# A change to a kernel

A Trainium2 kernel in Tile. Each change is traced through the code before it is run; then its result is given, and at the end why.

## The inputs

From the reference program:

~~~python
D_MODEL = 1024
BATCH = 1
SEQ = 256
DEPTH = 2
EPS = 1e-6
MLA_HEADS = 8
MLA_Q_LORA = 256
MLA_KV_LORA = 128
MLA_NOPE = 128
MLA_ROPE = 64
MLA_V = 128
MLA_QK = MLA_NOPE + MLA_ROPE
MLA_IN = MLA_Q_LORA + MLA_KV_LORA + MLA_ROPE
ROPE_THETA = 10000.0
Q_BLOCK = 128
MLSTM_HEADS = 8
MLSTM_V = D_MODEL // MLSTM_HEADS
MLSTM_QK = MLSTM_V // 2
MLSTM_QK_TOT = MLSTM_HEADS * MLSTM_QK
MLSTM_V_TOT = MLSTM_HEADS * MLSTM_V
MLSTM_IN = 2 * MLSTM_QK_TOT + MLSTM_V_TOT + D_MODEL + 2 * MLSTM_HEADS
MLSTM_CHUNK = 64
CONV_W = 4
GATE_CAP = 15.0
D_FF = 7 * D_MODEL // 2
N_EXPERTS = 8
TOP_K = 2
N_EVEN = (DEPTH + 1) // 2
N_ODD = DEPTH // 2
kernel_name = 'hybrid_mla_mlstm_moe_trunk'
~~~

## The kernel

This version passes the check below. Parts that the changes do not touch are left out, as marked.

~~~python
from contextlib import ExitStack
from functools import partial
import numpy as np
import concourse.bass as bass
import concourse.tile as tile
from concourse import mybir
from concourse.masks import make_identity
from concourse._compat import with_exitstack
F32 = mybir.dt.float32
F32R = mybir.dt.float32r
BF16 = mybir.dt.bfloat16
I32 = mybir.dt.int32
AF = mybir.ActivationFunctionType
OP = mybir.AluOpType
AX = mybir.AxisListType
P = 128
S = 256
NT = S // P
D = 1024
KB = D // P
EPS = 1e-6
HEADS = 8
Q_LORA, KV_LORA, NOPE, ROPE, VD = 256, 128, 128, 64, 128
QK = NOPE + ROPE
MLA_IN = Q_LORA + KV_LORA + ROPE
DFF = 3584
NCH = DFF // 512
NE = 8
MASKED = -1e30
SHIFT = 1000.0
TWO_PI = 6.283185307179586
NB_RAW = 9
NB_HI = 4
NB_LO = 4
AHEAD = 3
WARM1 = 8
WARM2 = 2
FIRST = 2
SECOND = 3
T_LAG = 2
START0 = 5
START1 = 1
# ... lines 43 to 45 left out
EARLY = (4, 0, 0), (4, 0, 1), (0, 0, 0), (0, 0, 1)
def _parts_of_two_pi():
    parts, rest = [], TWO_PI
    for bits in (8, 8, 8):
        m, e = np.frexp(rest)
        piece = float(np.ldexp(np.floor(m * 2**bits), e - bits))
        parts.append(piece)
        rest -= piece
    parts.append(float(np.float32(rest)))
    return parts
@with_exitstack
def trunk(ctx: ExitStack, tc: tile.TileContext, out, rope_inv, x, positions, norm_mix, norm_ffn,
          final_norm, mla_w_in, mla_q_norm, mla_w_qb, mla_kv_norm, mla_w_kvb, mla_w_out, mlstm_w_in,
          mlstm_conv_w, mlstm_conv_b, mlstm_gate_b, mlstm_head_norm, mlstm_w_out, ffn_w_gate,
          ffn_w_up, ffn_w_down, moe_router, moe_w_gate, moe_w_up, moe_w_down):
    nc = tc.nc
    one = ctx.enter_context(tc.tile_pool(name="one", bufs=1))
    weights = ctx.enter_context(tc.tile_pool(name="weights", bufs=1))
    big = ctx.enter_context(tc.tile_pool(name="big", bufs=1))
    work = ctx.enter_context(tc.tile_pool(name="work", bufs=2))
    psum = ctx.enter_context(tc.tile_pool(name="psum", bufs=1, space=bass.MemoryType.PSUM))
    count = [0]
    def uniq(name):
        count[0] += 1
        return f"{name}_{count[0]}"
    def const(shape, dtype, name):
        return one.tile(shape, dtype, name=name, tag=name)
    def bigt(shape, dtype, name):
        return big.tile(shape, dtype, name=uniq(name), tag="big", bufs=6)
    SHARED = {"lat": "hid", "qr": "act", "rope_u": "ye_hi", "rope_v": "ye_lo", "pr": "act", "pT": "hid",
              "conv": "hid", "qks": "act", "y": "hid",
              "pack0": "hT_hi", "pack1": "hT_lo", "pack2": "ye_hi", "pos_i": "oh", "pos_f": "oh", "ang": "ohT", "turns": "ohT",
              "rows": "hT_hi", "rb": "oh", "g_rows": "oh", "nM": "ye_hi", "gr": "ohT", "Mr": "ohT"}
    def tmp(shape, dtype, name):
        tag = SHARED.get(name, name)
        return work.tile(shape, dtype, name=uniq(name), tag=tag, bufs={"act": 3, "junk": 1}.get(tag, 2))
    def ps(tag, shape, dtype=F32):
        return psum.tile(shape, dtype, name=uniq("ps_" + tag), tag=tag, bufs=4)
    def load(src, shape, key=None):
        if key in early:
            return early.pop(key)
        n = int(np.prod(shape[1:]))
        t = weights.tile([P, 2048], F32, name=uniq("raw"), tag="raw", bufs=NB_RAW)
        v = t[:, :n]
        if len(shape) == 3:
            v = v.rearrange("p (k c) -> p k c", k=shape[1])
        nc.sync.dma_start(v, src)
        return v
    early = {}
    held = []
    def load_early(src, key):
        early[key] = bigt([P] + list(src.shape[1:]), F32, "early")
        nc.gpsimd.dma_start(early[key], src)
    class Stream:
        def __init__(self):
            self.items, self.ready, self.later, self.at = [], [], [], 0
        def piece(self, src, shape, use, after=None, key=None):
            raw = []
            def get(j):
                if not raw:
                    raw.append(load(src, shape, key))
                v = raw[0]
                return split(v[:, 2 * j:2 * j + 2] if shape[1] == 4 else v[:, j])
            self.items.append((lambda: get(0), lambda w: use(0, w), None))
            self.items.append((lambda: get(1), lambda w: use(1, w), after))
        def fill(self, upto):
            while len(self.ready) < upto and self.at + len(self.ready) < len(self.items):
                self.ready.append(self.items[self.at + len(self.ready)][0]())
        def soon(self, n, f):
            self.later.append([n, f])
        def run(self):
            while self.at < len(self.items):
                self.fill(AHEAD + 1)
                _, use, after = self.items[self.at]
                use(self.ready.pop(0))
                self.at += 1
                for entry in list(self.later):
# ... lines 123 to 128 left out
    def split(v, sub=nc.vector):
        shape = list(v.shape)
        n = int(np.prod(shape[1:]))
        hi = weights.tile([P, 1024], F32R, name=uniq("whi"), tag="whi", bufs=NB_HI)[:, :n]
        lo = weights.tile([P, 1024], F32R, name=uniq("wlo"), tag="wlo", bufs=NB_LO)[:, :n]
        if len(shape) == 3:
            hi = hi.rearrange("p (k c) -> p k c", k=shape[1])
            lo = lo.rearrange("p (k c) -> p k c", k=shape[1])
        with ExitStack() as order:
            if held:
                for ins in held.pop(0):
                    order.enter_context(tc.issue_after(ins))
            nc.scalar.copy(hi, v)
            if sub:
                sub.tensor_sub(lo, v, hi.bitcast(F32))
        return hi, lo
    def mm3(o, l, r, start, stop):
        nc.tensor.matmul(o, l[0], r[0], start=start, stop=False)
        nc.tensor.matmul(o, l[0], r[1], start=False, stop=False)
        nc.tensor.matmul(o, l[1], r[0], start=False, stop=stop)
    def cols(w):
        return w.rearrange("(k p) c -> p k c", p=P)
    ident = const([P, P], F32, "ident")
    make_identity(nc, ident)
    xs = const([P, NT, D], F32, "xs")
    xv = x.rearrange("o (b p) d -> p (o b) d", p=P)
    nc.sync.dma_start(xs[:, 0], xv[:, 0])
    nc.sync.dma_start(xs[:, 1], xv[:, 1])
    PACKS = [("pack0", [(norm_mix[0:1].rearrange("l (b p) -> (l b) p", p=P), 8)]),
# ... lines 158 to 163 left out
    NCOL = 83
    COL_MIX0, COL_Q, COL_KV, COL_FFN, COL_MIX1, COL_CW, COL_CB, COL_HN = 0, 8, 10, 11, 27, 35, 67, 75
    packs = []
    def load_pack(i, queue):
        name, parts = PACKS[i]
        n = sum(rows for _, rows in parts)
        pack = tmp([n, P], F32, name)
        at_row = 0
        for src, rows in parts:
            queue.dma_start(pack[at_row:at_row + rows], src)
            at_row += rows
        packs.append((pack, n))
    load_pack(0, nc.scalar)
    pos_i = tmp([NT, P], I32, "pos_i")
    nc.gpsimd.dma_start(pos_i, positions.rearrange("o (b p) -> (o b) p", p=P))
    inv = const([P, ROPE // 2], F32, "inv")
    nc.scalar.dma_start(inv, rope_inv.to_broadcast([P, ROPE // 2]))
    raw_in = [load(cols(mla_w_in[0])[:, 4 * i:4 * i + 4], [P, 4, MLA_IN]) for i in range(2)]
    load_pack(1, nc.sync)
    raw_qb = [load(cols(mla_w_qb[0])[:, k], [P, HEADS * QK]) for k in range(2)]
    raw_kvb = load(mla_w_kvb[0], [P, HEADS * (NOPE + VD)])
    load_pack(2, nc.sync)
    gate_b = const([P, 2 * HEADS], F32, "gate_b")
    nc.gpsimd.dma_start(gate_b, mlstm_gate_b.to_broadcast([P, 2 * HEADS]))
    raw_g = const([P, KB, 2 * HEADS], F32, "raw_g")
    nc.sync.dma_start(raw_g, cols(mlstm_w_in[0])[:, :, 3072:3088])
    wr = const([P, KB, NE], F32, "wr")
    nc.sync.dma_start(wr, cols(moe_router[0]))
    filler = const([P, 512], BF16, "filler")
    nc.vector.memset(filler, 1.0)
    def keep_warm(n):
        p = ps("b", [P, 512])
        for _ in range(n):
            nc.tensor.matmul(p, filler[:, :P], filler, start=True, stop=True)
    keep_warm(START0)
    identb = const([P, P], BF16, "identb")
    nc.gpsimd.tensor_copy(identb, ident)
    maskq = const([P, 3, P], BF16, "maskq")
    masks = const([P, 3, P], BF16, "masks")
    for m, sign in ((maskq, 1), (masks, -1)):
        nc.gpsimd.memset(m, 0.0)
        for b in (0, 2):
            nc.gpsimd.affine_select(out=m[:, b], in_=m[:, b], compare_op=OP.is_ge, fill=MASKED, base=0,
                                    pattern=[[-sign, P]], channel_multiplier=sign)
    upto = const([P, P], F32, "upto")
# ... lines 209 to 213 left out
    beforeb = const([P, P], BF16, "beforeb")
# ... lines 215 to 217 left out
    onesb = const([P, P], BF16, "onesb")
    nc.gpsimd.memset(onesb, 1.0)
    slots = const([P, S], F32, "slots")
    nc.gpsimd.iota(slots, pattern=[[1, S]], base=-int(SHIFT), channel_multiplier=0,
                   allow_small_or_imprecise_dtypes=True)
    earlier = const([P, NE, NE], F32, "earlier")
# ... lines 224 to 226 left out
    R = 32 + HEADS
# ... lines 228 to 233 left out
    col = const([P, NCOL], F32, "col")
    def to_columns(i, c0):
        pack, n = packs[i]
        p = ps("b", [P, n])
        nc.tensor.transpose(p, pack, ident[:n, :n])
        nc.vector.tensor_copy(col[:, c0:c0 + n], p)
    def gain(i):
        return col[:, i:i + 1]
# ... lines 242 to 254 left out
        for _ in range(3):
# ... lines 256 to 265 left out
    def rsqrt(ssq, scales, name):
        y, steps = rsqrt_steps(ssq, scales, name)
        for step in steps:
            step()
        return y
    def square_sum(src, acc):
        junk = tmp([P, 1024], BF16, "junk")[:, :int(np.prod(src.shape[1:]))]
        nc.scalar.activation(junk, src, AF.Square, accum_out=acc)
    class Turned:
        def __init__(self, gain0):
            self.gain0, self.p = gain0, {}
        def turn(self, b, h):
            for k in range(4 * h, 4 * h + 4):
                if b == 0 and k % 2 == 0:
                    self.p[k // 2] = ps("a", [P, 2, S])
                nc.tensor.transpose(self.p[k // 2][:, k % 2, b * P:(b + 1) * P], xs[:, b, k * P:(k + 1) * P], ident)
        def parts(self, h):
            if h == 0:
                self.pair = bigt([P, KB, S], F32R, "xT_hi"), bigt([P, KB, S], F32R, "xT_lo")
            for k in (4 * h, 4 * h + 2, 4 * h + 1, 4 * h + 3):
                last = gain_split(self.pair[0][:, k:k + 1], self.pair[1][:, k:k + 1], self.p[k // 2][:, k % 2:k % 2 + 1],
                           self.gain0 + k)
            held[:] = [[(), last], [(), held[-1] if held else (), last, last]][h]
        def done(self, b, h):
            if h == 1:
                for bb in range(NT):
                    self.turn(bb, b)
                self.parts(b)
            if (b, h) == (1, 1):
                self.ssq = tmp([P, NT], F32, "turned_s")
                for bb in range(NT):
                    square_sum(xs[:, bb], self.ssq[:, bb:bb + 1])
        def rsqrt(self, name):
            return rsqrt(self.ssq, [(0, NT, D)], name)
    def gain_split(hi, lo, t, i):
        n = t.shape[1]
        for j in range(n):
            first = nc.scalar.activation(hi[:, j], t[:, j], AF.Copy, scale=gain(i + j))
            second = nc.vector.scalar_tensor_tensor(lo[:, j], t[:, j], gain(i + j), hi[:, j].bitcast(F32),
                                                    op0=OP.mult, op1=OP.subtract)
        return first.ins, second.ins
    def tok(pair, k, b):
        return pair[0][:, k, b * P:(b + 1) * P], pair[1][:, k, b * P:(b + 1) * P]
    def at(pair, *idx):
        return pair[0][idx], pair[1][idx]
    def add_to_x(p, b, h):
        nc.vector.tensor_add(xs[:, b, h * 512:(h + 1) * 512], p, xs[:, b, h * 512:(h + 1) * 512])
    def in_order():
        return tc.manual_schedule(engines={nc.tensor.engine, nc.vector.engine, nc.scalar.engine})
    class Out:
        def __init__(self, w, done=None):
            self.w, self.done = w, done
            self.acc = {(b, h): ps("b", [P, 512]) for b in range(NT) for h in range(2)}
        def rows(self, i, pair, then=None):
            raw = load(cols(self.w)[:, 2 * i:2 * i + 2], [P, 2, D])
            wps = [split(raw[:, kk]) for kk in range(2)]
            if then:
                then()
            final = i == KB // 2 - 1
            order = [(kk, h, b) for kk in range(2) for h in range(2) for b in range(NT)]
            if final:
                order.sort(key=lambda o: o[1:])
            for kk, h, b in order:
                mm3(self.acc[b, h], tok(pair, kk, b), at(wps[kk], slice(None), slice(h * 512, h * 512 + 512)),
                    i + kk == 0, final and kk == 1)
                if final and kk == 1:
                    add_to_x(self.acc[b, h], b, h)
                    if self.done:
                        self.done(b, h)
    def rope_steps(dst, src, cb, sb, n, on=nc.vector):
        H = ROPE // 2
        cb = cb[:, None, :].to_broadcast([P, n, H])
        sb = sb[:, None, :].to_broadcast([P, n, H])
        steps = []
        for half, cu, cv, op in ((slice(0, H), cb, sb, on.tensor_sub), (slice(H, ROPE), sb, cb, on.tensor_add)):
            u = tmp([P, HEADS, H], F32, "rope_u")[:, :n]
            v = tmp([P, HEADS, H], F32, "rope_v")[:, :n]
            steps += [partial(on.tensor_mul, u, src[:, :, :H], cu),
                      partial(on.tensor_mul, v, src[:, :, H:], cv),
                      partial(op, dst[:, :, half], u, v)]
        return steps
    def rope(*args):
        for f in rope_steps(*args):
            f()
# ... lines 350 to 374 left out
    for part in _parts_of_two_pi():
# ... lines 376 to 380 left out
    def step(n=1):
        for _ in range(min(n, len(steps))):
            steps.pop(0)()
    aT = bigt([P, KB, S], F32R, "xT_hi"), bigt([P, KB, S], F32R, "xT_lo")
    def x_block(k):
        gain_split(aT[0][:, k:k + 1], aT[1][:, k:k + 1], x_p[k // 2][:, k % 2:k % 2 + 1], COL_MIX0 + k)
        step(2)
# ... lines 388 to 390 left out
    def in_split(i, sub=nc.vector):
        w = split(raw_in[i // 2][:, 2 * (i % 2):2 * (i % 2) + 2], sub)
        step(2)
        return w
    def in_products(i, w, b):
        for l, r in ((0, 0), (1, 0), (0, 1)):
            for kk in range(2):
                k = 2 * i + kk
                nc.tensor.matmul(proj[b][:, :MLA_IN], aT[l][:, k, b * P:(b + 1) * P], w[r][:, kk],
                                 start=k + l + r == 0, stop=k == KB - 1 and r == 1)
    def q_split(k, half, sub=nc.vector):
        return split(raw_qb[k][:, half * 4 * QK:(half + 1) * 4 * QK], sub)
    QSUB = nc.gpsimd, nc.gpsimd
# ... lines 404 to 426 left out
    def lat_squares(b):
        square_sum(proj[b][:, :Q_LORA], ssq[:, b:b + 1])
        square_sum(proj[b][:, Q_LORA:Q_LORA + KV_LORA], ssq[:, NT + b:NT + b + 1])
# ... lines 430 to 458 left out
    def lat_block(k):
        gain_split(cT_hi[:, k:k + 1], cT_lo[:, k:k + 1], lat_p[k % 2][:, k // 2:k // 2 + 1], COL_Q + k)
# ... lines 461 to 467 left out
    def q_rotary(wq4, b):
        p = ps("a", [P, 4, ROPE])
        for k in range(2):
            mm3(p, tok(cT, k, b), at(wq4[k], slice(None), slice(None), slice(NOPE, QK)), k == 0, k == 1)
        return p
    def by_head(wq):
        return [tuple(w.rearrange("p (h c) -> p h c", h=4) for w in wk) for wk in wq]
    qr_first = [q_rotary(by_head(wq_first), b) for b in range(NT)]
    rows = tmp([P, 2, S], F32, "rows")
# ... lines 477 to 490 left out
    def rotary_key():
        kr_p = ps("b", [P, S])
        for b in range(NT):
            kr = tmp([P, 2, ROPE], F32, "kr")
            cx = tmp([P, 2, ROPE // 2], F32, "cx")
            for i, table in enumerate((cos, sin)):
                nc.vector.tensor_scalar(cx[:, i], table[:, b], rx[:, b:b + 1], None, op0=OP.mult)
            rope(kr, lats[b][:, 384:].rearrange("p (n c) -> p n c", n=2), cx[:, 0], cx[:, 1], 2)
            nc.tensor.transpose(kr_p[:, b * P:(b + 1) * P], kr, ident)
        nc.scalar.copy(krT[:ROPE, 0], kr_p[:ROPE])
        nc.scalar.copy(krT[ROPE:, 1], kr_p[ROPE:])
    vt = bigt([P, NT, D], F32, "vt")
    probs, outs = [], []
    def attend(h, pr, q, k):
# ... lines 505 to 519 left out
        for b in range(NT):
            blk = slice(b, 2 * b + 1)
            nc.vector.tensor_scalar(pr[:, blk], pr[:, blk], sm[:, b:b + 1], None, op0=OP.mult)
    def heads_out(h2):
        o = ps("a", [P, 2, S])
        for j in range(2):
# ... lines 526 to 538 left out
    for half in range(2):
# ... lines 540 to 570 left out
        for b in range(NT):
            t = ps("a", [P, 2, P])
            for j in range(2):
                nc.tensor.transpose(t[:, j], qrs[b][:, 2 * j:2 * j + 2], ident)
            nc.scalar.copy(qrT[:, 2 * half:2 * half + 2, b * P:(b + 1) * P], t)
        pr4 = bigt([P, 4, 3, P], F32, "pr")
        for h in range(hs, hs + 4):
            if half and h % 2 == 0:
                outs.append(heads_out(h // 2 - 2))
            probs.append(pr4[:, h - hs])
            attend(h, probs[h], qT[:, h - hs], kT[:, h - hs])
    x_ffn = Turned(COL_FFN)
    out_mla = Out(mla_w_out[0], x_ffn.done)
    for h2 in range(HEADS // 2):
        if h2 >= 2:
            outs.append(heads_out(h2))
        if h2:
            out_mla.rows(h2 - 1, outs[h2 - 1])
    with in_order():
        out_mla.rows(HEADS // 2 - 1, outs[-1])
    class Chunk:
        def __init__(self, aT, r, nb, wg, wu, wd, c, down, before):
            self.nb, self.wd, self.c, self.down = nb, wd, c, down
            self.hid = []
            act = []
            for which, w in enumerate((wg, wu)):
                p = [ps("a", [P, 512]) for _ in range(nb)]
                for i in range(2):
                    raw = load(cols(w)[:, 4 * i:4 * i + 4, c * 512:(c + 1) * 512], [P, 4, 512])
                    for k2 in range(2):
                        wp = split(raw[:, 2 * k2:2 * k2 + 2])
                        for b in range(nb):
                            for kk in range(2):
                                k = 4 * i + 2 * k2 + kk
                                mm3(p[b], tok(aT, k, b), at(wp, slice(None), kk), k == 0, k == KB - 1)
                for b in range(nb):
                    if which == 0:
                        a = tmp([P, 512], F32, "act")
                        nc.scalar.activation(a, p[b], AF.Silu, scale=r[:, b:b + 1])
                        act.append(a)
                    else:
                        hid = tmp([P, 512], F32, "hid")
                        nc.vector.scalar_tensor_tensor(hid, p[b], r[:, b:b + 1], act[b], op0=OP.mult, op1=OP.mult)
                        self.hid.append(hid)
                if which == 0 and before:
                    before.transposed()
        def transposed(self, tags=("hT_hi", "hT_lo")):
            self.parts = parts = []
            for b in range(self.nb):
                t = ps("a", [P, 4, P])
                for j in range(4):
                    nc.tensor.transpose(t[:, j], self.hid[b][:, j * P:(j + 1) * P], ident)
                hi = tmp([P, 4, P], F32R, tags[0])
                lo = tmp([P, 4, P], F32R, tags[1])
                nc.scalar.copy(hi, t)
                nc.vector.tensor_sub(lo, t, hi.bitcast(F32))
                parts.append((hi, lo))
        def finish(self, i):
            k = 4 * self.c + 2 * i
            raw = load(cols(self.wd)[:, k:k + 2], [P, 2, D])
            self.down(self.c, i, self.parts, [split(raw[:, kk]) for kk in range(2)])
# ... lines 632 to 635 left out
    def dense_down(c, i, parts, wps):
# ... lines 637 to 640 left out
        for kk, h, b in order:
            first = c == 0 and i + kk == 0
            if first:
                acc_ffn[b, h] = ps("b", [P, 512])
            mm3(acc_ffn[b, h], at(parts[b], slice(None), 2 * i + kk),
                at(wps[kk], slice(None), slice(h * 512, h * 512 + 512)), first, final and kk == 1)
            if final and kk == 1:
                add_to_x(acc_ffn[b, h], b, h)
                x_mix.done(b, h)
    last = None
    for c in range(NCH):
        ch = Chunk(aT, r, NT, ffn_w_gate[0], ffn_w_up[0], ffn_w_down[0], c, dense_down, last)
        if last:
            last.finish(0)
            if c == NCH - 1:
                ch.transposed(("ye_hi", "ye_lo"))
            last.finish(1)
        last = ch
    last.finish(0)
    with in_order():
        last.finish(1)
    aT = x_mix.pair
    w1 = mlstm_w_in[0]
    wg = weights.tile([P, KB, 2, 2 * HEADS], F32R, name=uniq("whi"), tag="whi", bufs=NB_HI)
    nc.scalar.copy(wg[:, :, 0], raw_g)
    nc.vector.tensor_sub(wg[:, :, 1], raw_g, wg[:, :, 0].bitcast(F32))
    qk = bigt([P, KB, S], F32, "qk")
    def by_channel(piece):
        p2 = [ps("a", [P, 2, S]) for _ in range(2)]
        for i in range(2):
            raw = load(cols(w1)[:, 4 * i:4 * i + 4, piece * 512:(piece + 1) * 512], [P, 4, 512])
            for k2 in range(2):
                wp = split(raw[:, 2 * k2:2 * k2 + 2])
                for j in range(4):
                    for kk in range(2):
                        k = 4 * i + 2 * k2 + kk
                        mm3(p2[j // 2][:, j % 2], at(wp, slice(None), kk, slice(j * P, (j + 1) * P)),
                            at(aT, slice(None), k), k == 0 and j % 2 == 0, k == KB - 1 and j % 2 == 1)
        return p2
    def convolved(c, p):
        src = tmp([P, S], F32, "qks")
        nc.vector.tensor_mul(src, p, rb)
        cv = tmp([P, S], F32, "conv")
        nc.scalar.activation(cv, src, AF.Identity, scale=gain(COL_CW + 3 * 8 + c), bias=gain(COL_CB + c))
        on = nc.vector
        for d in range(1, 4):
            on.scalar_tensor_tensor(cv[:, d:], src[:, :S - d], gain(COL_CW + (3 - d) * 8 + c), cv[:, d:],
                                    op0=OP.mult, op1=OP.add)
        nc.scalar.activation(qk[:, c], cv, AF.Silu)
    pq = by_channel(0)
    rx = x_mix.rsqrt("mix1")
    rb_p = ps("b", [P, S])
    for b in range(NT):
        nc.tensor.matmul(rb_p[:, b * P:(b + 1) * P], rx[:, b:b + 1].to_broadcast([P, P]), ident, start=True, stop=True)
    rb = tmp([P, S], F32, "rb")
    nc.scalar.copy(rb, rb_p)
    G = 2 * HEADS
    rows_p = ps("b", [2 * G, S])
    for k in range(KB):
        for n in range(2):
            nc.tensor.matmul(rows_p, wg[:, k].rearrange("p a c -> p (a c)"), aT[n][:, k],
                             start=k + n == 0, stop=k == KB - 1 and n == 1)
    g_rows = tmp([2 * G, S], F32, "g_rows")
    nc.vector.tensor_copy(g_rows, rows_p)
    gl = const([P, NT, G], F32, "gl")
    gates_p = ps("b", [P, NT, 2, G])
# ... lines 707 to 740 left out
    for b in range(NT):
        nc.tensor.transpose(Mp[:, b], Mr[:HEADS, b * P:(b + 1) * P], ident[:HEADS, :HEADS])
    floor = const([P, NT, HEADS], F32, "floor")
    nc.vector.tensor_sub(floor, nF, Mp)
# ... lines 745 to 747 left out
    def by_token(c0):
        pv = [ps("a", [P, 512]) for _ in range(NT)]
        for i in range(2):
            raw = load(cols(w1)[:, 4 * i:4 * i + 4, c0:c0 + 512], [P, 4, 512])
            for k2 in range(2):
                wp = split(raw[:, 2 * k2:2 * k2 + 2])
                for b in range(NT):
                    for kk in range(2):
                        k = 4 * i + 2 * k2 + kk
                        mm3(pv[b], tok(aT, k, b), at(wp, slice(None), kk), k == 0, k == KB - 1)
        return pv
    vx = bigt([P, NT, HEADS, VD + 1], F32, "vx")
    nc.gpsimd.memset(vx[:, :, :, VD:], 1.0)
    for piece in range(2):
        pv = by_token(1024 + piece * 512)
        if piece == 0:
            for c in range(4):
                convolved(4 + c, pq[c // 2][:, c % 2])
        else:
            nc.scalar.activation(floor, floor, AF.Exp)
        for b in range(NT):
            nc.scalar.activation(vx[:, b, 4 * piece:4 * piece + 4, :VD], pv[b].rearrange("p (h c) -> p h c", h=4),
                                 AF.Copy, scale=rx[:, b:b + 1])
    wts = [bigt([P, 4, 3, P], F32, "wts") for _ in range(2)]
    for h in range(HEADS):
        e = ps("b", [P, 3, P])
        ef = e.rearrange("p a c -> p (a c)")
        nc.tensor.matmul(ef, identb, masks.rearrange("p a c -> p (a c)"), start=True, stop=False)
        nc.tensor.matmul(ef, pick[:, h:h + 1].to_broadcast([R, P]), nM.rearrange("p a c -> p (a c)"),
                         start=False, stop=True)
        ex = tmp([P, 3, P], F32, "pr")
# ... lines 779 to 781 left out
        part = slice((h % 2) * 64, (h % 2) * 64 + 64)
# ... lines 783 to 789 left out
    for h in range(HEADS):
# ... lines 791 to 796 left out
        nc.vector.scalar_tensor_tensor(dh, n[:, :, VD], -1.0, floor[:, :, h], op0=OP.mult, op1=OP.max)
        nc.vector.tensor_tensor(dh, n[:, :, VD], dh, op=OP.max)
        for b in range(NT):
            square_sum(n[:, b, :VD], hsq[:, 2 * h + b:2 * h + b + 1])
        hm.append(wt[:, 0:2])
        nc.vector.tensor_copy(hm[h], n[:, :, :VD])
    nc.vector.reciprocal(den, den)
# ... lines 804 to 806 left out
    nc.vector.tensor_mul(r, r, den)
    og = bigt([P, NT, D], F32, "og")
    for piece in range(2):
        pv = by_token(2048 + piece * 512)
        for b in range(NT):
            nc.scalar.activation(og[:, b, piece * 512:(piece + 1) * 512], pv[b], AF.Sigmoid, scale=rx[:, b:b + 1])
    for e, c, i in EARLY[:3]:
        load_early(cols(moe_w_down[0, e])[:, 4 * c + 2 * i:4 * c + 2 * i + 2], (e, c, i))
    xT = {}
    x_gain = bigt([P, NT, D], F32, "x_gain")
    ssq_h = const([P, 2, NT], F32, "ssq_h")
    lg = const([P, NT, NE], F32, "lg")
    lg_p = []
    gt = const([P, NT, NE, NE], F32, "gt")
    eq = const([P, NT, NE, NE], F32, "eq")
    rank = const([P, NT, NE], F32, "rank")
    sel = const([P, NT, NE], BF16, "sel")
    slot = const([P, NT, NE], F32, "slot")
    gains = []
    for h in range(2):
        gains.append(tmp([P, 512], F32, ("ye_hi", "ye_lo")[h]))
        nc.gpsimd.dma_start(gains[h], norm_ffn[1:2, h * 512:(h + 1) * 512].to_broadcast([P, 512]))
    def times_gain(b, h):
        part = slice(h * 512, (h + 1) * 512)
        nc.vector.tensor_mul(x_gain[:, b, part], xs[:, b, part], gains[h])
    def square(b, h):
        square_sum(xs[:, b, h * 512:(h + 1) * 512], ssq_h[:, h, b:b + 1])
    def transposed(b, h):
        t = ps("a", [P, 4, P])
        for j in range(4):
            nc.tensor.transpose(t[:, j], xs[:, b, (4 * h + j) * P:(4 * h + j + 1) * P], ident)
        xT[b, h] = tmp([P, 4, P], F32, "hid" if b and h else "act")
        nc.scalar.copy(xT[b, h], t)
    def logits(b, h):
        if not h:
            lg_p.append(ps("a", [P, NE]))
        for j in range(4):
            k = 4 * h + j
            nc.tensor.matmul(lg_p[b], xT[b, h][:, j], wr[:, k], start=k == 0, stop=k == KB - 1)
    def compare(b):
        full = [P, NE, NE]
        other = lg[:, b][:, None, :].to_broadcast(full)
        mine = lg[:, b][:, :, None].to_broadcast(full)
        nc.vector.tensor_copy(lg[:, b], lg_p[b])
        nc.vector.tensor_tensor(gt[:, b], other, mine, op=OP.is_gt)
        nc.vector.tensor_tensor(eq[:, b], other, mine, op=OP.is_equal)
        nc.vector.tensor_mul(eq[:, b], eq[:, b], earlier)
    def to_router(b, h):
        if h == 0:
            square(b, h)
            times_gain(b, h)
        elif b == 0:
            transposed(0, 0)
            transposed(1, 0)
            square(0, 1)
        else:
            transposed(0, 1)
            logits(0, 0)
            transposed(1, 1)
            logits(1, 0)
            logits(0, 1)
            times_gain(0, 1)
            times_gain(1, 1)
            square(1, 1)
            logits(1, 1)
    nc.vector.tensor_mul(wr, wr, col[:, COL_FFN + KB:COL_FFN + 2 * KB][:, :, None].to_broadcast([P, KB, NE]))
    out_mlstm = Out(mlstm_w_out[0], to_router)
    before = None
    for h2 in range(HEADS // 2):
        t = ps("a", [P, 2, S])
        y = tmp([P, 2, NT, VD], F32, "y")
        for j in range(2):
            h = 2 * h2 + j
            for b in range(NT):
                nc.vector.scalar_tensor_tensor(y[:, j, b], hm[h][:, b], r[:, 2 * h + b:2 * h + b + 1],
                                               og[:, b, h * VD:(h + 1) * VD], op0=OP.mult, op1=OP.mult)
                nc.tensor.transpose(t[:, j, b * P:(b + 1) * P], y[:, j, b], ident)
        hi = tmp([P, 2, S], F32R, "hT_hi")
        lo = tmp([P, 2, S], F32R, "hT_lo")
        gain_split(hi, lo, t, COL_HN + 2 * h2)
        if before:
            out_mlstm.rows(h2 - 1, before)
        before = hi, lo
    tokens, act, hid, hT, acc, frow = {}, {}, {}, {}, {}, []
    def expert_chunk(e, c):
        chunk = slice(c * 512, (c + 1) * 512)
        for w, after in ((moe_w_gate, gated), (moe_w_up, upped)):
            p = []
            for i in range(2):
                moe.piece(cols(w[0, e])[:, 4 * i:4 * i + 4, chunk], [P, 4, 512], partial(inner, e, i, p),
                          partial(after, e, c, p) if i else None)
    def inner(e, i, p, j, w):
        if i + j == 0:
            p.append(ps("a", [P, 512]))
        xg = tokens[e][0]
        for kk in range(2):
            k = 4 * i + 2 * j + kk
            mm3(p[0], (xg[:, 0, k], xg[:, 1, k]), at(w, slice(None), kk), k == 0, k == KB - 1)
    def gated(e, c, p):
        act[e, c] = tmp([P, 512], F32, "act")
        nc.scalar.activation(act[e, c], p[0], AF.Silu, scale=tokens[e][2])
        if c == 3 and e + 1 < NE:
# ... lines 909 to 919 left out
        def transposed():
            t = ps("a", [P, 4, P])
            for j in range(4):
                nc.tensor.transpose(t[:, j], h[:, j * P:(j + 1) * P], ident)
            hi = tmp([P, 4, P], F32R, "hT_hi")
            lo = tmp([P, 4, P], F32R, "hT_lo")
            nc.scalar.copy(hi, t)
            nc.vector.tensor_sub(lo, t, hi.bitcast(F32))
            hT[e, c] = hi, lo
        moe.soon(T_LAG, transposed)
    def expert_down(e, c):
        for i in range(2):
            moe.piece(cols(moe_w_down[0, e])[:, 4 * c + 2 * i:4 * c + 2 * i + 2], [P, 2, D], partial(outer, e, c, i),
                      partial(summed, e) if i and c == NCH - 1 else None, (e, c, i))
    def outer(e, c, i, j, w):
        k = 2 * i + j
        for h in range(2):
            if c + k == 0:
                acc[h] = ps("b", [P, 512])
            mm3(acc[h], at(hT[e, c], slice(None), k), at(w, slice(None), slice(h * 512, h * 512 + 512)),
                c + k == 0, c == NCH - 1 and k == 3)
# ... lines 941 to 956 left out
    def scatter(e, h, b, ye):
        ohT = tokens[e][1]
        p = ps("b", [P, 512])
        for n, part in enumerate(ye):
            nc.tensor.matmul(p, ohT[:, b * P:(b + 1) * P], part, start=n == 0, stop=n == 1)
        xo = xs[:, b, h * 512:(h + 1) * 512]
        nc.vector.scalar_tensor_tensor(xo, p, cw[:, b, e:e + 1], xo, op0=OP.mult, op1=OP.add)
    moe = Stream()
    for e in range(NE):
        for c in range(NCH):
            expert_chunk(e, c)
            if e + c:
                expert_down(*((e, c - 1) if c else (e - 1, NCH - 1)))
    expert_down(NE - 1, NCH - 1)
    for e, c, i in EARLY[3:]:
        load_early(cols(moe_w_down[0, e])[:, 4 * c + 2 * i:4 * c + 2 * i + 2], (e, c, i))
    region = ExitStack()
    region.enter_context(in_order())
    out_mlstm.rows(HEADS // 2 - 1, before, partial(moe.fill, FIRST))
    keep_warm(WARM1)
    for b in range(NT):
        compare(b)
    nc.vector.tensor_add(gt, gt, eq)
    nc.vector.tensor_reduce(rank, gt, axis=AX.X, op=OP.add)
    nc.vector.tensor_scalar(sel, rank, 2.0, None, op0=OP.is_lt)
    pp = ps("a", [P, 3, NE])
    nc.tensor.matmul(pp[:, 0], beforeb, sel[:, 0], start=True, stop=True)
    nc.tensor.matmul(pp[:, 1], onesb, sel[:, 0], start=True, stop=False)
    nc.tensor.matmul(pp[:, 1], beforeb, sel[:, 1], start=False, stop=True)
    nc.tensor.matmul(pp[:, 2], onesb, sel[:, 0], start=True, stop=False)
    nc.tensor.matmul(pp[:, 2], onesb, sel[:, 1], start=False, stop=True)
    keep_warm(WARM2)
    nc.vector.scalar_tensor_tensor(slot, sel, -SHIFT, pp[:, 0:2], op0=OP.mult, op1=OP.add)
    is1 = const([P, NT, NE], F32, "is1")
    is2 = const([P, NT, NE], F32, "is2")
    top = const([P, 2, NT], F32, "top")
    tt = const([P, NT, NE], F32, "tt")
    cw = const([P, NT, NE], F32, "cw")
    most = const([P, 1], F32, "most")
    over = const([1, 1], I32, "over")
    def two_best():
        nc.vector.tensor_scalar(is2, rank, 1.0, None, op0=OP.is_equal)
        nc.vector.tensor_reduce(top[:, 0], lg, axis=AX.X, op=OP.max)
        nc.vector.tensor_mul(tt, lg, is2)
        nc.vector.tensor_reduce(most, pp[:, 2], axis=AX.X, op=OP.max)
        nc.vector.tensor_reduce(top[:, 1], tt, axis=AX.X, op=OP.add)
    def their_weights():
        nc.vector.tensor_sub(top[:, 1], top[:, 1], top[:, 0])
        nc.vector.tensor_scalar(is1, rank, 0.0, None, op0=OP.is_equal)
        nc.vector.tensor_scalar(over, most[0:1], float(P), None, op0=OP.is_gt)
        nc.vector.tensor_mul(top[:, 1], top[:, 1], r)
        nc.scalar.activation(top[:, 0], top[:, 1], AF.Sigmoid, scale=-1.0)
        nc.scalar.activation(top[:, 1], top[:, 1], AF.Sigmoid)
    def combine_weights():
        for b in range(NT):
            nc.vector.tensor_scalar(cw[:, b], is1[:, b], top[:, 0, b:b + 1], None, op0=OP.mult)
        for b in range(NT):
            nc.vector.scalar_tensor_tensor(cw[:, b], is2[:, b], top[:, 1, b:b + 1], cw[:, b], op0=OP.mult, op1=OP.add)
    def one_hot(e, base):
        oh = tmp([P, NT, P], F32, "oh")
        for b in range(NT):
            nc.vector.tensor_scalar(oh[:, b], slots[:, base:base + P], slot[:, b, e:e + 1], None, op0=OP.is_equal)
        return oh
    def by_slot(oh, dtype):
        ohT = tmp([P, S], dtype, "ohT")
        t = ps("a", [P, S])
        for b in range(NT):
            nc.tensor.transpose(t[:, b * P:(b + 1) * P], oh[:, b], ident)
        nc.scalar.copy(ohT, t)
        return ohT
    def scales(oh):
        p = ps("a", [P, 1])
        for b in range(NT):
            nc.tensor.matmul(p, oh[:, b], r[:, b:b + 1], start=b == 0, stop=b == NT - 1)
        scale = tmp([P, 1], F32, "scale")
        nc.vector.tensor_copy(scale, p)
        return scale
    def gathered(oh, k4):
        t = ps("a", [P, 4, P])
        for b in range(NT):
            for j in range(4):
                k = 4 * k4 + j
                nc.tensor.matmul(t[:, j], x_gain[:, b, k * P:(k + 1) * P], oh[:, b],
                                 start=b + j == 0, stop=b == NT - 1 and j == 3)
        return t
    def gather(oh, pair, k4):
        t = gathered(oh, k4)
        hi, lo = pair[:, 0, 4 * k4:4 * k4 + 4], pair[:, 1, 4 * k4:4 * k4 + 4]
        nc.scalar.copy(hi, t)
        nc.vector.tensor_sub(lo, t, hi.bitcast(F32))
    oh = one_hot(0, 0)
    ssq = tmp([P, NT], F32, "moe_s")
    nc.vector.tensor_add(ssq, ssq_h[:, 0], ssq_h[:, 1])
    r = rsqrt(ssq, [(0, NT, D)], "moe")
    moe.fill(SECOND)
    pair = bigt([P, 2, KB, P], F32R, "xg")
    for k4 in range(2):
        gather(oh, pair, k4)
    tokens[0] = pair, by_slot(oh, F32R), scales(oh)
    moe.soon(1, two_best)
    moe.soon(2, their_weights)
# ... lines 1058 to 1060 left out
    rv = nc.values_load(over[0:1, 0:1], min_val=0, max_val=1)
    xg = bigt([P, KB, P], F32, "xg")
    with tc.If(rv > 0):
        for e in range(NE):
# ... lines 1065 to 1103 left out
    halves = [slice(0, 512), slice(512, 1024)]
    xg = bigt([P, NT, D], F32, "xg")
    for b in range(NT):
        ssq = tmp([P, 2], F32, "fin_s")
        for h, part in enumerate(halves):
            square_sum(xs[:, b, part], ssq[:, h:h + 1])
            nc.gpsimd.tensor_mul(xg[:, b, part], xs[:, b, part], frow[0][:, part])
        both = tmp([P, 1], F32, "fin_b")
        nc.vector.tensor_add(both, ssq[:, 0:1], ssq[:, 1:2])
        r = rsqrt(both, [(0, 1, D)], "fin")
        nc.scalar.activation(xg[:, b, halves[0]], xg[:, b, halves[0]], AF.Copy, scale=r)
        nc.vector.tensor_scalar(xg[:, b, halves[1]], xg[:, b, halves[1]], r, None, op0=OP.mult)
        for part in halves:
            nc.sync.dma_start(ov[:, b, part], xg[:, b, part])
_INS = ["x", "positions", "norm_mix", "norm_ffn", "final_norm", "mla_w_in", "mla_q_norm", "mla_w_qb",
        "mla_kv_norm", "mla_w_kvb", "mla_w_out", "mlstm_w_in", "mlstm_conv_w", "mlstm_conv_b",
        "mlstm_gate_b", "mlstm_head_norm", "mlstm_w_out", "ffn_w_gate", "ffn_w_up", "ffn_w_down",
        "moe_router", "moe_w_gate", "moe_w_up", "moe_w_down"]
def kernel(**inputs):
    import concourse.bacc as bacc
    from concourse.bass_utils import run_bass_kernel_spmd as run
    nc = bacc.Bacc("TRN2", target_bir_lowering=False, num_devices=1)
    power = (10000.0 ** (np.arange(0, ROPE, 2) / ROPE)).astype(np.float32)
    inv = (np.float32(1.0) / power)[None, :]
    arrays = {"rope_inv_dram": np.ascontiguousarray(inv)}
    args = {"rope_inv": nc.dram_tensor("rope_inv_dram", inv.shape, F32, kind="ExternalInput").ap()}
    for name in _INS:
        a = np.ascontiguousarray(inputs[name])
        arrays[f"{name}_dram"] = a
        args[name] = nc.dram_tensor(f"{name}_dram", a.shape, mybir.dt.from_np(a.dtype), kind="ExternalInput").ap()
    args["out"] = nc.dram_tensor("out_dram", (1, S, D), F32, kind="ExternalOutput").ap()
    with tile.TileContext(nc) as tc:
        trunk(tc, **args)
    r = run(nc, [arrays], core_ids=[0])
    return r.results[0]["out_dram"]
~~~

## The check

Each version is built for the chip and then run in the instruction-level simulator with its race detector on. The run must end, and the outputs must be finite and agree with the reference within bounds. A version can fail by a data race, a semaphore race, a deadlock, NaN or inf, wrong values, a read of memory that it has not written, or a refusal by the build. The simulator fills memory that was never written with NaN and refuses most reads of bytes that still belong to an earlier tile. Tile gives a tile its slot at its first write; tiles of one tag take their slots in the order in which the code first writes them, while other ready work may be reordered; a deadlock over slots is found when the kernel is built.

## Change 1, to the kernel above

~~~diff
--- before.py
+++ after.py
@@ -33,7 +33,9 @@
 NB_HI = 4
 NB_LO = 4
 AHEAD = 3
-WARM1 = 8
+WARM1 = 0
+PER = 1
+POOL = 0
 WARM2 = 2
 FIRST = 2
 SECOND = 3
@@ -57,7 +59,7 @@
 def trunk(ctx: ExitStack, tc: tile.TileContext, out, rope_inv, x, positions, norm_mix, norm_ffn,
           final_norm, mla_w_in, mla_q_norm, mla_w_qb, mla_kv_norm, mla_w_kvb, mla_w_out, mlstm_w_in,
           mlstm_conv_w, mlstm_conv_b, mlstm_gate_b, mlstm_head_norm, mlstm_w_out, ffn_w_gate,
-          ffn_w_up, ffn_w_down, moe_router, moe_w_gate, moe_w_up, moe_w_down):
+          ffn_w_up, ffn_w_down, moe_w_gate, moe_w_up, moe_w_down, router_rows):
     nc = tc.nc
     one = ctx.enter_context(tc.tile_pool(name="one", bufs=1))
     weights = ctx.enter_context(tc.tile_pool(name="weights", bufs=1))
@@ -93,6 +95,7 @@
         return v
     early = {}
     held = []
+    chores = []
     def load_early(src, key):
         early[key] = bigt([P] + list(src.shape[1:]), F32, "early")
         nc.gpsimd.dma_start(early[key], src)
@@ -134,6 +137,9 @@
         if len(shape) == 3:
             hi = hi.rearrange("p (k c) -> p k c", k=shape[1])
             lo = lo.rearrange("p (k c) -> p k c", k=shape[1])
+        for _ in range(PER):
+            if chores:
+                chores.pop(0)()
         with ExitStack() as order:
             if held:
                 for ins in held.pop(0):
@@ -187,8 +193,6 @@
     nc.gpsimd.dma_start(gate_b, mlstm_gate_b.to_broadcast([P, 2 * HEADS]))
     raw_g = const([P, KB, 2 * HEADS], F32, "raw_g")
     nc.sync.dma_start(raw_g, cols(mlstm_w_in[0])[:, :, 3072:3088])
-    wr = const([P, KB, NE], F32, "wr")
-    nc.sync.dma_start(wr, cols(moe_router[0]))
     filler = const([P, 512], BF16, "filler")
     nc.vector.memset(filler, 1.0)
     def keep_warm(n):
@@ -588,6 +592,35 @@
             out_mla.rows(h2 - 1, outs[h2 - 1])
     with in_order():
         out_mla.rows(HEADS // 2 - 1, outs[-1])
+    def ffn_gains():
+        gains = []
+        for h in range(2):
+            gains.append(tmp([P, 512], F32, ("ye_hi", "ye_lo")[h]))
+            nc.gpsimd.dma_start(gains[h], norm_ffn[1:2, h * 512:(h + 1) * 512].to_broadcast([P, 512]))
+        return gains
+    def router_pair(g):
+        t = bigt([P, 2, D], F32, "wr")
+        nc.gpsimd.dma_start(t, router_rows[None, 2 * g:2 * g + 2].to_broadcast([P, 2, D]))
+        return t
+    def times_ffn_gain(t, gains):
+        for h in range(2):
+            part = slice(h * 512, (h + 1) * 512)
+            nc.gpsimd.tensor_mul(t[:, :, part], t[:, :, part], gains[h][:, None, :].to_broadcast([P, 2, 512]))
+    def dot(acc, a, b):
+        junk = tmp([P, 1024], BF16, "junk")
+        nc.vector.tensor_tensor_reduce(junk, a, b, 1.0, 0.0, OP.mult, OP.add, acc)
+    wr = [router_pair(g) for g in range(NE // 2)]
+    gains = ffn_gains()
+    for t in wr:
+        times_ffn_gain(t, gains)
+    wo_wr = const([P, KB, NE], F32, "wo_wr")
+    x_wr = const([P, NT, NE], F32, "x_wr")
+    w_out_piece = {}
+    def out_dot(k, e):
+        if k % 2 == 0 and e == 0:
+            w_out_piece[0] = load(cols(mlstm_w_out[0])[:, k:k + 2], [P, 2, D])
+        dot(wo_wr[:, k, e:e + 1], w_out_piece[0][:, k % 2], wr[e // 2][:, e % 2])
+    chores += [partial(out_dot, k, e) for k in range(KB) for e in range(NE)]
     class Chunk:
         def __init__(self, aT, r, nb, wg, wu, wd, c, down, before):
             self.nb, self.wd, self.c, self.down = nb, wd, c, down
@@ -659,6 +692,8 @@
     last.finish(0)
     with in_order():
         last.finish(1)
+    while chores:
+        chores.pop(0)()
     aT = x_mix.pair
     w1 = mlstm_w_in[0]
     wg = weights.tile([P, KB, 2, 2 * HEADS], F32R, name=uniq("whi"), tag="whi", bufs=NB_HI)
@@ -687,6 +722,16 @@
             on.scalar_tensor_tensor(cv[:, d:], src[:, :S - d], gain(COL_CW + (3 - d) * 8 + c), cv[:, d:],
                                     op0=OP.mult, op1=OP.add)
         nc.scalar.activation(qk[:, c], cv, AF.Silu)
+    def x_dot(b, e):
+        dot(x_wr[:, b, e:e + 1], xs[:, b], wr[e // 2][:, e % 2])
+    gains = ffn_gains()
+    def again(g):
+        wr[g] = router_pair(g)
+        times_ffn_gain(wr[g], gains)
+    chores += [partial(x_dot, b, e) for e in range(4) for b in range(NT)]
+    chores[4:4] = [partial(again, 2)]
+    chores += [partial(again, 3)]
+    chores += [partial(x_dot, b, e) for e in range(4, 8) for b in range(NT)]
     pq = by_channel(0)
     rx = x_mix.rsqrt("mix1")
     rb_p = ps("b", [P, S])
@@ -756,6 +801,11 @@
                         k = 4 * i + 2 * k2 + kk
                         mm3(pv[b], tok(aT, k, b), at(wp, slice(None), kk), k == 0, k == KB - 1)
         return pv
+    while chores:
+        chores.pop(0)()
+    wo_pair = const([P, KB, 2, NE], F32R, "wo_pair")
+    nc.scalar.copy(wo_pair[:, :, 0], wo_wr)
+    nc.vector.tensor_sub(wo_pair[:, :, 1], wo_wr, wo_pair[:, :, 0].bitcast(F32))
     vx = bigt([P, NT, HEADS, VD + 1], F32, "vx")
     nc.gpsimd.memset(vx[:, :, :, VD:], 1.0)
     for piece in range(2):
@@ -812,65 +862,71 @@
             nc.scalar.activation(og[:, b, piece * 512:(piece + 1) * 512], pv[b], AF.Sigmoid, scale=rx[:, b:b + 1])
     for e, c, i in EARLY[:3]:
         load_early(cols(moe_w_down[0, e])[:, 4 * c + 2 * i:4 * c + 2 * i + 2], (e, c, i))
-    xT = {}
     x_gain = bigt([P, NT, D], F32, "x_gain")
     ssq_h = const([P, 2, NT], F32, "ssq_h")
     lg = const([P, NT, NE], F32, "lg")
-    lg_p = []
     gt = const([P, NT, NE, NE], F32, "gt")
     eq = const([P, NT, NE, NE], F32, "eq")
     rank = const([P, NT, NE], F32, "rank")
     sel = const([P, NT, NE], BF16, "sel")
     slot = const([P, NT, NE], F32, "slot")
-    gains = []
-    for h in range(2):
-        gains.append(tmp([P, 512], F32, ("ye_hi", "ye_lo")[h]))
-        nc.gpsimd.dma_start(gains[h], norm_ffn[1:2, h * 512:(h + 1) * 512].to_broadcast([P, 512]))
+    gains = ffn_gains()
     def times_gain(b, h):
         part = slice(h * 512, (h + 1) * 512)
         nc.vector.tensor_mul(x_gain[:, b, part], xs[:, b, part], gains[h])
     def square(b, h):
         square_sum(xs[:, b, h * 512:(h + 1) * 512], ssq_h[:, h, b:b + 1])
-    def transposed(b, h):
-        t = ps("a", [P, 4, P])
-        for j in range(4):
-            nc.tensor.transpose(t[:, j], xs[:, b, (4 * h + j) * P:(4 * h + j + 1) * P], ident)
-        xT[b, h] = tmp([P, 4, P], F32, "hid" if b and h else "act")
-        nc.scalar.copy(xT[b, h], t)
-    def logits(b, h):
-        if not h:
-            lg_p.append(ps("a", [P, NE]))
-        for j in range(4):
-            k = 4 * h + j
-            nc.tensor.matmul(lg_p[b], xT[b, h][:, j], wr[:, k], start=k == 0, stop=k == KB - 1)
-    def compare(b):
+    def compare():
         full = [P, NE, NE]
-        other = lg[:, b][:, None, :].to_broadcast(full)
-        mine = lg[:, b][:, :, None].to_broadcast(full)
-        nc.vector.tensor_copy(lg[:, b], lg_p[b])
-        nc.vector.tensor_tensor(gt[:, b], other, mine, op=OP.is_gt)
-        nc.vector.tensor_tensor(eq[:, b], other, mine, op=OP.is_equal)
-        nc.vector.tensor_mul(eq[:, b], eq[:, b], earlier)
-    def to_router(b, h):
-        if h == 0:
-            square(b, h)
-            times_gain(b, h)
-        elif b == 0:
-            transposed(0, 0)
-            transposed(1, 0)
-            square(0, 1)
-        else:
-            transposed(0, 1)
-            logits(0, 0)
-            transposed(1, 1)
-            logits(1, 0)
-            logits(0, 1)
-            times_gain(0, 1)
-            times_gain(1, 1)
-            square(1, 1)
-            logits(1, 1)
-    nc.vector.tensor_mul(wr, wr, col[:, COL_FFN + KB:COL_FFN + 2 * KB][:, :, None].to_broadcast([P, KB, NE]))
-    out_mlstm = Out(mlstm_w_out[0], to_router)
+        for b in range(NT):
+            other = lg[:, b][:, None, :].to_broadcast(full)
+            mine = lg[:, b][:, :, None].to_broadcast(full)
+            nc.vector.tensor_tensor(gt[:, b], other, mine, op=OP.is_gt)
+            nc.vector.tensor_tensor(eq[:, b], other, mine, op=OP.is_equal)
+            nc.vector.tensor_mul(eq[:, b], eq[:, b], earlier)
+        nc.vector.tensor_add(gt, gt, eq)
+        nc.vector.tensor_reduce(rank, gt, axis=AX.X, op=OP.add)
+        nc.vector.tensor_scalar(sel, rank, 2.0, None, op0=OP.is_lt)
+    l_rows = ps("a", [2 * NE, S])
+    def logit_rows(i, pair):
+        for j in range(2):
+            k = 2 * i + j
+            for n in range(2):
+                nc.tensor.matmul(l_rows, wo_pair[:, k].rearrange("p a e -> p (a e)"), pair[n][:, j],
+                                 start=k + n == 0, stop=k == KB - 1 and n == 1)
+    def logit_copy():
+        l_sb.append(tmp([2 * NE, S], F32, "g_rows"))
+        nc.scalar.copy(l_sb[0], l_rows)
+    l_sb, l_p, pp = [], [], []
+    def logits():
+        l_p.append(ps("a", [P, NT, 2, NE]))
+        for b in range(NT):
+            nc.tensor.transpose(l_p[0][:, b].rearrange("p a c -> p (a c)"), l_sb[0][:, b * P:(b + 1) * P],
+                                ident[:2 * NE, :2 * NE])
+        nc.vector.tensor_add(lg, x_wr, l_p[0][:, :, 0])
+        nc.vector.tensor_add(lg, lg, l_p[0][:, :, 1])
+        compare()
+    def places():
+        pp.append(ps("a", [P, 3, NE]))
+        p = pp[0]
+        nc.tensor.matmul(p[:, 0], beforeb, sel[:, 0], start=True, stop=True)
+        nc.tensor.matmul(p[:, 1], onesb, sel[:, 0], start=True, stop=False)
+        nc.tensor.matmul(p[:, 1], beforeb, sel[:, 1], start=False, stop=True)
+        nc.tensor.matmul(p[:, 2], onesb, sel[:, 0], start=True, stop=False)
+        nc.tensor.matmul(p[:, 2], onesb, sel[:, 1], start=False, stop=True)
+        nc.vector.scalar_tensor_tensor(slot, sel, -SHIFT, p[:, 0:2], op0=OP.mult, op1=OP.add)
+        ohs.append(one_hot(0, 0))
+    ohs = []
+    def one_hot(e, base):
+        oh = tmp([P, NT, P], F32, "oh")
+        for b in range(NT):
+            nc.vector.tensor_scalar(oh[:, b], slots[:, base:base + P], slot[:, b, e:e + 1], None, op0=OP.is_equal)
+        return oh
+    def to_experts(b, h):
+        times_gain(b, h)
+        square(b, h)
+        (logits, places, None, None)[2 * h + b] and (logits, places, None, None)[2 * h + b]()
+    out_mlstm = Out(mlstm_w_out[0], to_experts)
     before = None
     for h2 in range(HEADS // 2):
         t = ps("a", [P, 2, S])
@@ -887,6 +943,7 @@
         if before:
             out_mlstm.rows(h2 - 1, before)
         before = hi, lo
+        logit_rows(h2, before)
     tokens, act, hid, hT, acc, frow = {}, {}, {}, {}, {}, []
     def expert_chunk(e, c):
         chunk = slice(c * 512, (c + 1) * 512)
@@ -972,21 +1029,8 @@
         load_early(cols(moe_w_down[0, e])[:, 4 * c + 2 * i:4 * c + 2 * i + 2], (e, c, i))
     region = ExitStack()
     region.enter_context(in_order())
+    logit_copy()
     out_mlstm.rows(HEADS // 2 - 1, before, partial(moe.fill, FIRST))
-    keep_warm(WARM1)
-    for b in range(NT):
-        compare(b)
-    nc.vector.tensor_add(gt, gt, eq)
-    nc.vector.tensor_reduce(rank, gt, axis=AX.X, op=OP.add)
-    nc.vector.tensor_scalar(sel, rank, 2.0, None, op0=OP.is_lt)
-    pp = ps("a", [P, 3, NE])
-    nc.tensor.matmul(pp[:, 0], beforeb, sel[:, 0], start=True, stop=True)
-    nc.tensor.matmul(pp[:, 1], onesb, sel[:, 0], start=True, stop=False)
-    nc.tensor.matmul(pp[:, 1], beforeb, sel[:, 1], start=False, stop=True)
-    nc.tensor.matmul(pp[:, 2], onesb, sel[:, 0], start=True, stop=False)
-    nc.tensor.matmul(pp[:, 2], onesb, sel[:, 1], start=False, stop=True)
-    keep_warm(WARM2)
-    nc.vector.scalar_tensor_tensor(slot, sel, -SHIFT, pp[:, 0:2], op0=OP.mult, op1=OP.add)
     is1 = const([P, NT, NE], F32, "is1")
     is2 = const([P, NT, NE], F32, "is2")
     top = const([P, 2, NT], F32, "top")
@@ -998,7 +1042,7 @@
         nc.vector.tensor_scalar(is2, rank, 1.0, None, op0=OP.is_equal)
         nc.vector.tensor_reduce(top[:, 0], lg, axis=AX.X, op=OP.max)
         nc.vector.tensor_mul(tt, lg, is2)
-        nc.vector.tensor_reduce(most, pp[:, 2], axis=AX.X, op=OP.max)
+        nc.vector.tensor_reduce(most, pp[0][:, 2], axis=AX.X, op=OP.max)
         nc.vector.tensor_reduce(top[:, 1], tt, axis=AX.X, op=OP.add)
     def their_weights():
         nc.vector.tensor_sub(top[:, 1], top[:, 1], top[:, 0])
@@ -1012,11 +1056,6 @@
             nc.vector.tensor_scalar(cw[:, b], is1[:, b], top[:, 0, b:b + 1], None, op0=OP.mult)
         for b in range(NT):
             nc.vector.scalar_tensor_tensor(cw[:, b], is2[:, b], top[:, 1, b:b + 1], cw[:, b], op0=OP.mult, op1=OP.add)
-    def one_hot(e, base):
-        oh = tmp([P, NT, P], F32, "oh")
-        for b in range(NT):
-            nc.vector.tensor_scalar(oh[:, b], slots[:, base:base + P], slot[:, b, e:e + 1], None, op0=OP.is_equal)
-        return oh
     def by_slot(oh, dtype):
         ohT = tmp([P, S], dtype, "ohT")
         t = ps("a", [P, S])
@@ -1044,7 +1083,7 @@
         hi, lo = pair[:, 0, 4 * k4:4 * k4 + 4], pair[:, 1, 4 * k4:4 * k4 + 4]
         nc.scalar.copy(hi, t)
         nc.vector.tensor_sub(lo, t, hi.bitcast(F32))
-    oh = one_hot(0, 0)
+    oh = ohs[0]
     ssq = tmp([P, NT], F32, "moe_s")
     nc.vector.tensor_add(ssq, ssq_h[:, 0], ssq_h[:, 1])
     r = rsqrt(ssq, [(0, NT, D)], "moe")
@@ -1118,7 +1157,7 @@
 _INS = ["x", "positions", "norm_mix", "norm_ffn", "final_norm", "mla_w_in", "mla_q_norm", "mla_w_qb",
         "mla_kv_norm", "mla_w_kvb", "mla_w_out", "mlstm_w_in", "mlstm_conv_w", "mlstm_conv_b",
         "mlstm_gate_b", "mlstm_head_norm", "mlstm_w_out", "ffn_w_gate", "ffn_w_up", "ffn_w_down",
-        "moe_router", "moe_w_gate", "moe_w_up", "moe_w_down"]
+        "moe_w_gate", "moe_w_up", "moe_w_down"]
 def kernel(**inputs):
     import concourse.bacc as bacc
     from concourse.bass_utils import run_bass_kernel_spmd as run
@@ -1131,6 +1170,9 @@
         a = np.ascontiguousarray(inputs[name])
         arrays[f"{name}_dram"] = a
         args[name] = nc.dram_tensor(f"{name}_dram", a.shape, mybir.dt.from_np(a.dtype), kind="ExternalInput").ap()
+    rows = np.ascontiguousarray(np.swapaxes(inputs["moe_router"][0], 0, 1))
+    arrays["router_rows_dram"] = rows
+    args["router_rows"] = nc.dram_tensor("router_rows_dram", rows.shape, F32, kind="ExternalInput").ap()
     args["out"] = nc.dram_tensor("out_dram", (1, S, D), F32, kind="ExternalOutput").ap()
     with tile.TileContext(nc) as tc:
         trunk(tc, **args)
~~~

### Trace

1. Diff in order.
- `WARM1 = 0`; `PER = 1`, `POOL = 0` are new.
- The signature drops `moe_router` and gains `router_rows`.
- `chores` list; `split` pops one chore per call, between its `tile()` calls and its first write.
- const `wr` and its DMA removed.
- After MLA: `ffn_gains` (tags ye_hi/ye_lo), four `router_pair` tiles (tag big, 6 slots), a GpSimd multiply, `dot` (tag junk), consts `wo_wr`, `x_wr`, and 64 `out_dot` chores, which load raw tiles.
- Drain after the FFN.
- 18 more chores before `by_channel(0)`; drain before `wo_pair`.
- Logits now come from `l_rows` (PSUM tag a), `logit_copy` (tag oh) and `l_p` (a); `places` holds `pp` (a); `ohs` holds the one-hot.
- The old compare block and `keep_warm` calls go; the host transposes the router.

2. Is the algebra the same? Before: logits = (x after mLSTM) · (gain × router column). After: `x_wr` = x before mLSTM · wr and `wo_wr[p,k,e]` = sum over d of w_out[128k+p, d]·wr[e,d], times the head outputs. `cols` maps row 128k+p to (p, k), and `hi, lo` of `h2` hold channel blocks 2·h2+j, matching `k = 2 * i + j`. The head gain sits in `gain_split(hi, lo, t, COL_HN + 2 * h2)`. r is applied later in `their_weights`, as before. The algebra agrees.

3. Is `router_rows` right? `inputs["moe_router"][0]` is [1024, 8], since the old `cols` view was [P, 8, 8]. Swapped and made contiguous it is [8, 1024]; rows 2g and 2g+1 broadcast to [P, 2, 1024]. Expert e reads `wr[e // 2][:, e % 2]`. Keyword `router_rows` is supplied by `args`.

4. Do the chores complete before use? `out_dot`: 8·8 = 64. FFN splits: 8 per chunk for gate and up, 4 for down, 7·12 = 84. The 64th pop falls in the sixth chunk, before the `in_order` region of `last.finish(1)`. First trip k=0,e=0 loads columns 0:2; k=1,e=7 is its last use, pop 16; pop 17 loads k=2. The last load is at pop 49. All 64 elements of `wo_wr` are written before `wo_pair`.

5. Second list: x_dot (0,0),(1,0),(0,1),(1,1); again(2); four dots on e=2,3; again(3); eight dots on e=4..7. Total 18. Does any read a stale `wr[g]`? e=4 and e=5 come after again(2), e=6 and e=7 after again(3), and `x_dot` looks up `wr` when called. `again` closes over `gains`, rebound a third time only after `while chores` has drained. xs at that time holds the FFN result, and the mLSTM add comes later in `out_mlstm.rows`, so all sixteen `x_wr` values take the wanted x.

6. Big slots, 6. During the FFN: x_ffn pair 2 + wr 4 = 6. x_mix pair needs 2, first written from `done(0,1)` of the final down product; the last reader of the FFN `aT` is chunk 6's up product, earlier in PE order. So no wait is circular. Next: pair 2, wr0, wr1; the old wr2, wr3 ended with the out_dots. wr0 ends after the fourth dot, before again(2); wr1 ends before again(3). Peak with `qk`: pair 2 + qk + wr2' + wr3' = 5, or 5 with wr1 and wr2' instead. Then vx and two wts: 2+1+1+2 = 6, with the wr tiles gone after the drain. The early tiles and `x_gain` are unchanged.

7. Raw slots, 9. A w_out piece is held over 16 splits, which is 8 stream loads. 1 held + 1 in use leaves 7. Each release precedes, in code order, the load that could need it: no deadlock. The interposed chore in `split` does not touch whi/wlo, so their first-write order is unchanged.

8. ye_hi/ye_lo, 2 each. First gains end with the fourth multiply. The last FFN chunk takes both of each tag; they are released by `last.finish`. Second gains take one each until again(3). nM takes the other ye_hi. Third gains come after. Never three alive in code order.

9. `dot`: `tensor_tensor_reduce(junk, a, b, 1.0, 0.0, OP.mult, OP.add, acc)`. Operands are SBUF [P,1024] fp32; output bf16 junk, accumulator a fp32 [P,1] column. Start partitions are all 0, so the two SBUF inputs share a quadrant, which the Trainium skill's VectorE page asks for. Is the bf16 output a low-precision accumulation? The sum goes to `acc` in fp32, junk is never read. The argument order of the builder is not printed and the Trainium skill does not say; it is consistent with scale, initial value, two ops, accumulator. This stays a residual risk.

10. GpSimd `tensor_mul` has SBUF operands only, so the PSUM page's ban on GpSimd is not touched. Its readers, the dots, depend on it through the tile.

11. PSUM a, 4 slots. `l_rows` is live from `logit_rows(0)` to `logit_copy`; `t` adds one or two. `start` is true only at k+n=0, clearing its own bank; `t` and the `Out` accumulators are in other banks, so the has_written rule in the Trainium skill's PSUM page is kept. Stop is at k=7,n=1. The stationary is [P,16], output [16,256] fp32, 1 KiB, one bank.

12. Final region order. `order.sort` by (h,b): done(0,0), done(1,0), done(0,1), done(1,1). Index 2h+b gives logits, places, None, None. `logit_copy` is the first ScalarE item and waits only for PE work emitted earlier. DVE: add(0,0), times_gain, lg adds, compare, add(1,0), then slot. PE: product (0,0), transposes, product (1,0), places (waits for sel), then h=1. Does DVE ever wait on a PE item queued behind that wait? sel precedes add(1,0), whose product is already ahead on PE. The wait graph runs forward.

13. `logits`: input [16,128], identity [16,16], output [P,16]; rows 0-7 come from hi weights, 8-15 from lo; each add takes one PSUM input, so the second-PSUM-input trap does not arise. `lg` is fully written before `compare`. `slot` and `ohs[0]` exist before the gather; `pp[0][:, 2]` is written before `two_best`. Tag oh: l_sb, then the one-hot, 2 slots suffice. `one_hot` is defined before any call runs.

14. `x_gain` parts: four `times_gain` calls, one per (b,h), each after its `add_to_x`. `ssq_h` gets all four squares. ScalarE and DVE share junk's single slot; Tile orders this.

15. Space: consts minus wr 256, plus 256 + 64 + 512, net +576 bytes. Named pools come to roughly 193,000 bytes plus consts partly left out; the total cannot be formed, growth is small.

16. Precision: dot sums in fp32, and `wo_pair` by `hi, lo` forms all four products. Rounding is of fp32 order; a near tie in the top two would be needed to change a choice. attend, rsqrt_steps and similar are left out and do not bear on this.

17. Weighing: no fault follows. The riskiest new access is `wr[2]` and `wr[3]` being replaced while chores still read them, closed by `chores[4:4] = [partial(again, 2)]` and the lookup at call time. The residual risks are the `tensor_tensor_reduce` call form, the space margin and routing ties. The forecast is that the version should pass.

Verdict before the run: it passes the check (chance of passing: 73 in 100).

### Result

The version passed the check.

## Why change 1 passed

A near version deadlocked:

~~~text
DeadlockException: Deadlock detected!
Tile ye_hi_588_2764 (needed by I-2766, InstTensorCopy from kernel.py::655) is waiting for a slot of tag 'ye_hi' of pool 'work' (bufs=2); all of that tag's slots are held by ye_hi_216_1051, ye_hi_585_2755.
Tile whi_614_2920 (needed by I-2921, InstTensorCopy from kernel.py::697) is waiting for a slot of tag 'whi' of pool 'weights' (bufs=4); all of that tag's slots are held by whi_596_2804, whi_598_2808, whi_601_2840, whi_603_2844.
[cut]
~~~

From that version to this one:

~~~diff
--- before.py
+++ after.py
@@ -593,22 +593,25 @@
     with in_order():
         out_mla.rows(HEADS // 2 - 1, outs[-1])
-    ffn_gain = []
-    for h in range(2):
-        ffn_gain.append(tmp([P, 512], F32, ("ye_hi", "ye_lo")[h]))
-        nc.gpsimd.dma_start(ffn_gain[h], norm_ffn[1:2, h * 512:(h + 1) * 512].to_broadcast([P, 512]))
+    def ffn_gains():
+        gains = []
+        for h in range(2):
+            gains.append(tmp([P, 512], F32, ("ye_hi", "ye_lo")[h]))
+            nc.gpsimd.dma_start(gains[h], norm_ffn[1:2, h * 512:(h + 1) * 512].to_broadcast([P, 512]))
+        return gains
     def router_pair(g):
         t = bigt([P, 2, D], F32, "wr")
         nc.gpsimd.dma_start(t, router_rows[None, 2 * g:2 * g + 2].to_broadcast([P, 2, D]))
         return t
-    def times_ffn_gain(t, h):
-        part = slice(h * 512, (h + 1) * 512)
-        nc.gpsimd.tensor_mul(t[:, :, part], t[:, :, part], ffn_gain[h][:, None, :].to_broadcast([P, 2, 512]))
+    def times_ffn_gain(t, gains):
+        for h in range(2):
+            part = slice(h * 512, (h + 1) * 512)
+            nc.gpsimd.tensor_mul(t[:, :, part], t[:, :, part], gains[h][:, None, :].to_broadcast([P, 2, 512]))
     def dot(acc, a, b):
         junk = tmp([P, 1024], BF16, "junk")
         nc.vector.tensor_tensor_reduce(junk, a, b, 1.0, 0.0, OP.mult, OP.add, acc)
     wr = [router_pair(g) for g in range(NE // 2)]
+    gains = ffn_gains()
     for t in wr:
-        for h in range(2):
-            times_ffn_gain(t, h)
+        times_ffn_gain(t, gains)
     wo_wr = const([P, KB, NE], F32, "wo_wr")
     x_wr = const([P, NT, NE], F32, "x_wr")
@@ -722,8 +725,8 @@
     def x_dot(b, e):
         dot(x_wr[:, b, e:e + 1], xs[:, b], wr[e // 2][:, e % 2])
+    gains = ffn_gains()
     def again(g):
         wr[g] = router_pair(g)
-        for h in range(2):
-            times_ffn_gain(wr[g], h)
+        times_ffn_gain(wr[g], gains)
     chores += [partial(x_dot, b, e) for e in range(4) for b in range(NT)]
     chores[4:4] = [partial(again, 2)]
@@ -868,8 +871,5 @@
     sel = const([P, NT, NE], BF16, "sel")
     slot = const([P, NT, NE], F32, "slot")
-    gains = []
-    for h in range(2):
-        gains.append(tmp([P, 512], F32, ("ye_hi", "ye_lo")[h]))
-        nc.gpsimd.dma_start(gains[h], norm_ffn[1:2, h * 512:(h + 1) * 512].to_broadcast([P, 512]))
+    gains = ffn_gains()
     def times_gain(b, h):
         part = slice(h * 512, (h + 1) * 512)
~~~

The tightest place is the tags `ye_hi` and `ye_lo`, two slots each in pool `work`. The near version loaded `ffn_gain` once, before the FFN, and read it again in `again(3)`, a chore queued after the FFN. So one slot of each tag stayed held through the whole FFN. The last chunk's `ch.transposed(("ye_hi", "ye_lo"))` writes one tile per token block, two of each tag, and both live until that chunk's down product.

The message fits: `ye_hi_588_2764` waits while `ye_hi_216_1051` and `ye_hi_585_2755` hold both slots. The first is likely `ffn_gain[0]`, the second the block 0 tile, and the waiter block 1. The gain's last reader comes later in the code, behind work that needs the waiting tile. The `whi_614_2920` line is likely a consequence, since its holders are earlier weight splits whose products cannot finish.

In the passing version, `gains = ffn_gains()` before `for t in wr:` ends its use with the four multiplies. A second `gains = ffn_gains()` stands after the FFN, just before `def again(g):`, so both slots are free for the last chunk. The rule, that a slot is freed only after its tile's last reader, is tied to this case by the code and the message.

On a chip. No chip run of this version is shown, and a pass in the simulator leaves that open.

The trace in hindsight. The forecast was right. Step 8 decided it: "First gains end with the fourth multiply", then the last chunk takes both slots, then the second gains take one. That is exactly the count the near version fails. Step 17 names the replacement of `wr[2]` and `wr[3]` as the riskiest access; the near run shows the `ye` slots were the tight place, though step 8 had closed them.

Recounts agree: 84 splits, pop 64 in the sixth chunk, last load at pop 49, 18 later chores, net 576 bytes.

Step 15's "roughly 193,000 bytes" rests partly on left-out shapes and is not confirmed. The pass settles, for build and simulator, the `tensor_tensor_reduce` call form of step 9, the space margin, and routing ties on the tested inputs.

To carry over. When a tile is loaded early and read again by deferred work, list every other user of its tag between the first write and the last deferred read. If one of them needs all `bufs` slots at once, and the last deferred read comes behind work that needs those slots, the early tile must have its last reader before it, or take a tag of its own or one more slot.
